# A change to a kernel

A Trainium2 kernel in Tile. Each change is traced through the code before it is run; then its result is given, and at the end why.

## The inputs

From the reference program:

~~~python
D_MODEL = 1024
BATCH = 1
SEQ = 512
DEPTH = 1
CHUNK = 64
Q_BLOCK = 128
SB_HEADS = 8
SB_HEAD_DIM = 64
DA_HEADS = 4
DA_HEAD_DIM = 64
SB_WIDTH = SB_HEADS * SB_HEAD_DIM
DA_WIDTH = DA_HEADS * 2 * DA_HEAD_DIM
IN_WIDTH = 3 * SB_WIDTH + 3 * DA_WIDTH
N_BRANCH = 2
ROPE_THETA = 500000.0
ROPE_DIM = DA_HEAD_DIM // 4
D_FF = ((8 * D_MODEL // 3 + 255) // 256) * 256
EPS = 1e-6
NEG_INF = -1e30
kernel_name = "hybrid_stickbreak_diffattn_gated_block"
_drawn_inputs = setup_inputs
def setup_inputs(seed: int = 0) -> dict:
    key = jax.random.key(seed)
    ks = jax.random.split(key, 20)
    L = DEPTH
    def w(k, shape, fan_in):
        return jax.random.normal(k, shape, jnp.float32) * fan_in ** -0.5
    def gain(k, shape):
        return 1.0 + 0.02 * jax.random.normal(k, shape, jnp.float32)
    return {
        "x": jax.random.normal(ks[0], (BATCH, SEQ, D_MODEL), jnp.float32),
        "g_mix": gain(ks[1], (L, D_MODEL)),
        "w_in": w(ks[2], (L, D_MODEL, IN_WIDTH), D_MODEL),
        "g_q": gain(ks[3], (L, DA_HEAD_DIM)),
        "g_k": gain(ks[4], (L, DA_HEAD_DIM)),
        "lam_q1": 0.1 * jax.random.normal(ks[5], (L, DA_HEAD_DIM), jnp.float32),
        "lam_k1": 0.1 * jax.random.normal(ks[6], (L, DA_HEAD_DIM), jnp.float32),
        "lam_q2": 0.1 * jax.random.normal(ks[7], (L, DA_HEAD_DIM), jnp.float32),
        "lam_k2": 0.1 * jax.random.normal(ks[8], (L, DA_HEAD_DIM), jnp.float32),
        "g_sub": gain(ks[9], (L, 2 * DA_HEAD_DIM)),
        "w_branch_a": w(ks[10], (L, SB_WIDTH, D_MODEL), SB_WIDTH),
        "w_branch_b": w(ks[11], (L, DA_WIDTH, D_MODEL), DA_WIDTH),
        "w_gate": w(ks[12], (L, D_MODEL, N_BRANCH * D_MODEL), D_MODEL),
        "b_gate": 0.02 * jax.random.normal(ks[13], (L, N_BRANCH * D_MODEL), jnp.float32),
        "w_out": w(ks[14], (L, D_MODEL, D_MODEL), D_MODEL),
        "g_ffn": gain(ks[15], (L, D_MODEL)),
        "w_ffn_gate": w(ks[16], (L, D_MODEL, D_FF), D_MODEL),
        "w_ffn_up": w(ks[17], (L, D_MODEL, D_FF), D_MODEL),
        "w_ffn_down": w(ks[18], (L, D_FF, D_MODEL), D_FF),
    }
def setup_inputs(seed=0):
    import zlib
    import numpy as np
    out = dict(_drawn_inputs(seed))
    spreads = {}
    factors = {'g_mix': 2.906,
     'g_q': 5.309,
     'g_k': 6.721,
     'lam_q1': 8.0,
     'lam_k2': 3.501,
     'g_sub': 5.956,
     'b_gate': 8.0,
     'g_ffn': 4.304}
    for name, (base, spread) in spreads.items():
        noise = np.random.default_rng([zlib.crc32(name.encode()), seed]).standard_normal(out[name].shape)
        drawn = base * np.exp(spread * noise) if base else spread * noise
        out[name] = __import__('jax').numpy.asarray(drawn.astype(out[name].dtype))
    for name, factor in factors.items():
        out[name] = (out[name] * factor).astype(out[name].dtype)
    return out
~~~

## The kernel

This version passes the check below.

~~~python
import math
from contextlib import ExitStack
import concourse.bass as bass
import concourse.tile as tile
from concourse import mybir
from concourse.masks import make_identity
from concourse._compat import with_exitstack
F32 = mybir.dt.float32
F32R = mybir.dt.float32r
AF = mybir.ActivationFunctionType
ALU = mybir.AluOpType
AX = mybir.AxisListType
P = 128
S = 512
D = 1024
KT = D // P
NTB = S // P
NF = 22
EPS = 1e-6
LAMBDA_INIT = 0.8 - 0.6 * math.exp(-0.3 * 0)
SCALE = 64 ** -0.5
NEG = -1e30
WARM = 2
DA_ROUNDS, DA_STAG, DA_LEAD = 33, 5, 6
SB_ROUNDS, SB_STAG = 40, 4
@with_exitstack
def block_kernel(
    ctx: ExitStack,
    tc: tile.TileContext,
    xT: bass.AP,
    w_tc: bass.AP,
    w_ct: bass.AP,
    w_gate: bass.AP,
    w_br: bass.AP,
    w_out: bass.AP,
    w_fg: bass.AP,
    w_fu: bass.AP,
    w_dn: bass.AP,
    cols: bass.AP,
    gqk: bass.AP,
    lamv: bass.AP,
    trig: bass.AP,
    out: bass.AP,
):
    nc = tc.nc
    const = ctx.enter_context(tc.tile_pool(name="const", bufs=1))
    wraw = ctx.enter_context(tc.tile_pool(name="wraw", bufs=4))
    wspl = ctx.enter_context(tc.tile_pool(name="wspl", bufs=3))
    blk = ctx.enter_context(tc.tile_pool(name="blk", bufs=77))
    small = ctx.enter_context(tc.tile_pool(name="small", bufs=4))
    psp = ctx.enter_context(tc.tile_pool(name="psp", bufs=8, space=bass.MemoryType.PSUM))
    uid = [0]
    def B(dt=F32, name="b"):
        uid[0] += 1
        return blk.tile([P, S], dt, tag="b", name=f"{name}{uid[0]}")
    def PS(name="ps"):
        uid[0] += 1
        return psp.tile([P, S], F32, tag="ps", name=f"{name}{uid[0]}")
    def f(ap):
        return ap.bitcast(F32)
    def split(h, l, src):
        nc.scalar.copy(out=h, in_=src)
        nc.vector.tensor_tensor(out=l, in0=src, in1=f(h), op=ALU.subtract)
    class Stream:
        AHEAD, SPLIT = 4, 2
        def __init__(self, srcs):
            self.srcs, self.raw, self.hl, self.at = srcs, {}, {}, 0
        def load(self, i):
            if i < len(self.srcs) and i not in self.raw:
                src = self.srcs[i]
                n = src.shape[-1]
                t = wraw.tile([P, 1024], F32, tag="raw", name=f"raw{i}")
                self.raw[i] = (t, n)
                if i >= KT // 2:
                    nc.sync.dma_start(out=t[:, :n], in_=src)
        def split(self, i):
            if i < len(self.srcs) and i not in self.hl:
                self.load(i)
                t, n = self.raw.pop(i)
                h = wspl.tile([P, 1024], F32R, tag="wh", name=f"wh{i}")
                l = wspl.tile([P, 1024], F32R, tag="wl", name=f"wl{i}")
                split(h[:, :n], l[:, :n], t[:, :n])
                self.hl[i] = (h, l)
        def half(self, kt):
            i, sl = kt // 2, slice((kt % 2) * S, (kt % 2 + 1) * S)
            t, _ = self.raw[i]
            if kt % 2 == 0:
                h = wspl.tile([P, 1024], F32R, tag="wh", name=f"wh{i}")
                l = wspl.tile([P, 1024], F32R, tag="wl", name=f"wl{i}")
                self.hl[i] = self.part = (h, l)
            h, l = self.part
            split(h[:, sl], l[:, sl], t[:, sl])
            if kt % 2:
                self.raw.pop(i)
        def next(self):
            i = self.at
            self.at += 1
            if i >= KT // 2:
                for j in range(i, i + self.SPLIT):
                    self.split(j)
            for j in range(i, i + self.AHEAD + 1):
                if j not in self.hl:
                    self.load(j)
            return self.hl.pop(i)
    da_fill = [("v", 0), ("v", 1), ("ct", 0), ("a", 0), ("a", 1), ("a", 2), ("a", 3), ("ct", 1)]
    sb_fill = [("a", 4), ("a", 5), ("b", 0), ("ct", 2), ("a", 6), ("b", 1), ("b", 2), ("ct", 3)]
    sb_fill += [("b", 3), ("b", 4), ("b", 5), ("b", 6), ("b", 7), ("a", 7)]
    srcs = [w_tc[i, c] for i in range(2) for c in range(4)]
    for kind, i in da_fill + sb_fill:
        if kind == "v":
            srcs += [w_tc[2 + i, c] for c in range(4)]
        elif kind == "ct":
            srcs += [w_ct[i], w_ct[4 + i]]
        elif kind == "a":
            srcs.append(w_gate[i])
        else:
            srcs += [w_gate[8 + i], w_br[i, 1]]
    srcs += [w_br[d, 0] for d in range(8)]
    srcs += [w_out[d] for d in range(8)]
    for n in range(NF):
        srcs += [w_fg[n], w_fu[n]]
    for d in range(8):
        srcs += [w_dn[d, :, 0:1024], w_dn[d, :, 1024:2048], w_dn[d, :, 2048:2816]]
    ws = Stream(srcs)
    xts = []
    colt = const.tile([P, 40], F32, name="colt")
    nc.sync.dma_start(out=colt, in_=cols)
    for kt in range(KT):
        t = B(name="xt")
        nc.sync.dma_start(out=t, in_=xT[:, kt])
        xts.append(t)
        ws.load(kt // 2)
        sl = slice((kt % 2) * S, (kt % 2 + 1) * S)
        nc.sync.dma_start(out=ws.raw[kt // 2][0][:, sl], in_=srcs[kt // 2][:, sl])
    g_mix, g_ffn, b_gate, g_sub = colt[:, 0:8], colt[:, 8:16], colt[:, 16:32], colt[:, 32:33]
    gqkt = const.tile([P, 2, 64], F32, name="gqkt")
    nc.sync.dma_start(out=gqkt, in_=gqk)
    trigt = const.tile([P, NTB, 2, 16], F32, name="trigt")
    nc.sync.dma_start(out=trigt, in_=trig)
    lamt = const.tile([P, 4, 64], F32, name="lamt")
    nc.sync.dma_start(out=lamt, in_=lamv)
    ones = const.tile([P, S], F32, name="ones")
    nc.vector.memset(ones, 1.0)
    warm = PS("warm")
    for _ in range(WARM):
        nc.tensor.matmul(out=warm, lhsT=ones[:, 0:P], rhs=ones, start=True, stop=True)
    epst = const.tile([P, 1], F32, name="epst")
    nc.gpsimd.memset(epst, EPS)
    ident = const.tile([P, P], F32, name="ident")
    make_identity(nc, ident)
    hs = []
    def prep(kt):
        h, l = B(F32R, "hh"), B(F32R, "hl")
        nc.scalar.activation(out=h, in_=xts[kt], func=AF.Copy, scale=g_mix[:, kt : kt + 1])
        nc.vector.scalar_tensor_tensor(
            out=l, in0=xts[kt], scalar=g_mix[:, kt : kt + 1], in1=f(h), op0=ALU.mult, op1=ALU.subtract
        )
        hs.append((h, l))
    def mm3(ps, w, a, first, last):
        (wh, wl), (ah, al) = w, a
        nc.tensor.matmul(out=ps, lhsT=wh, rhs=ah, start=first, stop=False)
        nc.tensor.matmul(out=ps, lhsT=wh, rhs=al, start=False, stop=False)
        nc.tensor.matmul(out=ps, lhsT=wl, rhs=ah, start=False, stop=last)
    def proj_tc(pss):
        w = None
        for kt in range(KT):
            if kt >= len(hs):
                prep(kt)
                ws.half(kt)
            if kt % 2 == 0:
                w = ws.next()
            wh, wl = w
            hh, hl = hs[kt]
            wsl = slice((kt % 2) * S, (kt % 2 + 1) * S)
            for i, (hx, wx) in enumerate(((hh, wh), (hl, wh), (hh, wl))):
                for tb in range(NTB):
                    nc.tensor.matmul(
                        out=pss[tb], lhsT=hx[:, tb * P : (tb + 1) * P], rhs=wx[:, wsl],
                        start=(kt == 0 and i == 0), stop=(kt == KT - 1 and i == 2),
                    )
            yield
    def proj_ct(ps, acts, first=True, last=True):
        wh, wl = ws.next()
        n = len(acts)
        for kt in range(n):
            sl = slice(kt * P, (kt + 1) * P)
            mm3(ps, (wh[:, sl], wl[:, sl]), acts[kt], first and kt == 0, last and kt == n - 1)
            if kt % 4 == 3 or kt == n - 1:
                yield
    def drain(gen):
        for _ in gen:
            pass
    def full_tc():
        pss = [PS("pt") for _ in range(NTB)]
        drain(proj_tc(pss))
        return pss
    def full_ct(acts, **kw):
        ps = kw.pop("ps", None) or PS("pc")
        drain(proj_ct(ps, acts, **kw))
        return ps
    pq = full_tc()
    acc = B(name="acc")
    nc.scalar.activation(out=acc, in_=xts[0], func=AF.Square)
    for kt in range(1, KT):
        sq = B(name="xsq")
        nc.scalar.activation(out=sq, in_=xts[kt], func=AF.Square)
        nc.gpsimd.tensor_tensor(out=acc, in0=acc, in1=sq, op=ALU.add)
    def token_sums(ps, off, src):
        for tb in range(NTB):
            nc.tensor.matmul(
                out=ps[:, off + tb : off + tb + 1], lhsT=src[:, tb * P : (tb + 1) * P], rhs=ones[:, 0:1],
                start=True, stop=True,
            )
    def token_rows(ps, cols_):
        for tb in range(NTB):
            nc.tensor.matmul(
                out=ps[:, tb * P : (tb + 1) * P], lhsT=cols_[:, tb : tb + 1].broadcast_to([P, P]), rhs=ident,
                start=True, stop=True,
            )
    pss_ = PS("pss")
    token_sums(pss_, 0, acc)
    rt = const.tile([P, NTB], F32, name="rt")
    nc.scalar.activation(out=rt, in_=pss_[:, 0:NTB], func=AF.Sqrt, scale=1.0 / D, bias=epst)
    nc.vector.reciprocal(out=rt, in_=rt)
    sct = const.tile([P, 2, NTB], F32, name="sct")
    nc.vector.tensor_scalar(out=sct[:, 0], in0=rt, scalar1=SCALE, scalar2=None, op0=ALU.mult)
    nc.vector.tensor_scalar(out=sct[:, 1], in0=rt, scalar1=-SCALE, scalar2=None, op0=ALU.mult)
    def qk_norm(pss, gi):
        sts = small.tile([P, NTB, 8], F32, tag="st", name=f"st{gi}")
        for tb in range(NTB):
            sq = B(name="sq")
            nc.scalar.activation(out=sq, in_=pss[tb], func=AF.Square, scale=rt[:, tb : tb + 1])
            nc.vector.reduce_sum(out=sts[:, tb], in_=sq.rearrange("p (g d) -> p g d", d=64), axis=AX.X)
        nc.scalar.activation(out=sts, in_=sts, func=AF.Sqrt, scale=1.0 / 64, bias=epst)
        nc.vector.reciprocal(out=sts, in_=sts)
        outs = []
        for tb in range(NTB):
            st = sts[:, tb]
            nc.vector.tensor_scalar(out=st, in0=st, scalar1=rt[:, tb : tb + 1], scalar2=None, op0=ALU.mult)
            qn = B(name="qn")
            q3 = qn.rearrange("p (g d) -> p g d", d=64)
            nc.vector.tensor_tensor(
                out=q3, in0=pss[tb].rearrange("p (g d) -> p g d", d=64),
                in1=st.unsqueeze(2).broadcast_to([P, 8, 64]), op=ALU.mult,
            )
            nc.gpsimd.tensor_tensor(
                out=q3, in0=q3, in1=gqkt[:, gi : gi + 1, :].broadcast_to([P, 8, 64]), op=ALU.mult,
            )
            t1 = small.tile([P, 8, 16], F32, tag="t1", name=f"t1{gi}{tb}")
            t2 = small.tile([P, 8, 16], F32, tag="t2", name=f"t2{gi}{tb}")
            cosb = trigt[:, tb, 0:1, :].broadcast_to([P, 8, 16])
            nc.gpsimd.tensor_tensor(out=t1, in0=q3[:, :, 0:16], in1=cosb, op=ALU.mult)
            for hf in range(2):
                o = slice(hf * 8, hf * 8 + 8)
                i = slice(8 - hf * 8, 16 - hf * 8)
                nc.gpsimd.tensor_tensor(
                    out=t2[:, :, o], in0=q3[:, :, i],
                    in1=trigt[:, tb, 1:2, o].broadcast_to([P, 8, 8]), op=ALU.mult,
                )
            nc.gpsimd.tensor_tensor(out=q3[:, :, 0:16], in0=t1, in1=t2, op=ALU.add)
            outs.append(qn)
        return outs
    qn = qk_norm(pq, 0)
    pk = full_tc()
    rbc = const.tile([P, S], F32, name="rbc")
    psr = PS("psr")
    token_rows(psr, rt)
    nc.vector.tensor_copy(out=rbc, in_=psr)
    kn = qk_norm(pk, 1)
    lpr = const.tile([P, 2, 64], F32, name="lpr")
    nc.vector.tensor_tensor(out=lpr, in0=lamt[:, 0:2], in1=lamt[:, 2:4], op=ALU.mult)
    lsum = const.tile([P, 2], F32, name="lsum")
    nc.vector.reduce_sum(out=lsum, in_=lpr, axis=AX.X)
    nc.scalar.activation(out=lsum, in_=lsum, func=AF.Exp)
    nlam = const.tile([P, 1], F32, name="nlam")
    nc.vector.tensor_tensor(out=nlam, in0=lsum[:, 1:2], in1=lsum[:, 0:1], op=ALU.subtract)
    nc.vector.tensor_scalar(out=nlam, in0=nlam, scalar1=-LAMBDA_INIT, scalar2=None, op0=ALU.add)
    gsub = const.tile([P, 1], F32, name="gsub")
    nc.vector.tensor_scalar(out=gsub, in0=g_sub, scalar1=1.0 - LAMBDA_INIT, scalar2=None, op0=ALU.mult)
    vda, vsb, sts_sb = [], [], {}
    o_a, o_b = [None] * 4, [None] * 4
    of = {}
    gA, mB = [None] * 8, [None] * 8
    pending = []
    sig_on = [False]
    def evac_vda(pv):
        for tb in range(NTB):
            h, l = B(F32R, "vh"), B(F32R, "vl")
            rtb = rt[:, tb : tb + 1]
            nc.scalar.activation(out=h, in_=pv[tb], func=AF.Copy, scale=rtb)
            nc.vector.scalar_tensor_tensor(
                out=l, in0=pv[tb], scalar=rtb, in1=f(h), op0=ALU.mult, op1=ALU.subtract
            )
            vda.append((h, l))
    def evac_vsb(pv):
        for tb in range(NTB):
            rtb = rt[:, tb : tb + 1]
            row = []
            for hf in range(2):
                v = B(F32R, "vs")
                v3 = v.rearrange("p (h x) -> p h x", x=P)
                src = pv[tb][:, hf * 256 : (hf + 1) * 256].rearrange("p (h d) -> p h d", d=64)
                nc.scalar.activation(out=v3[:, :, 0:64], in_=src, func=AF.Copy, scale=rtb)
                nc.vector.scalar_tensor_tensor(
                    out=v3[:, :, 64:128], in0=src, scalar=rtb, in1=f(v3[:, :, 0:64]),
                    op0=ALU.mult, op1=ALU.subtract,
                )
                row.append(v)
            vsb.append(row)
    def stack_q(src, g):
        a, b = slice(64 * g, 64 * g + 64), slice(64 - 64 * g, 128 - 64 * g)
        q = B(F32R, "sq")
        nc.scalar.copy(out=q[a], in_=src[a])
        nc.vector.tensor_tensor(out=q[b], in0=src[a], in1=f(q[a]), op=ALU.subtract)
        return q
    def stack_k(src, g):
        a, b = slice(64 * g, 64 * g + 64), slice(64 - 64 * g, 128 - 64 * g)
        kh, kl = B(F32R, "skh"), B(F32R, "skl")
        nc.scalar.copy(out=kh[a], in_=src[a])
        nc.scalar.copy(out=kh[b], in_=src[a])
        for o in (a, b):
            nc.vector.tensor_tensor(out=kl[o], in0=src[a], in1=f(kh[a]), op=ALU.subtract)
        return kh, kl
    UNITS = [(3,), (2, 0), (1,)]
    TOFF = {3: 0, 2: 0, 0: 384, 1: 0}
    def scores(st, unit):
        q, kh, kl = st
        ps = PS("sc")
        for tb in unit:
            w, o = (tb + 1) * P, TOFF[tb]
            nc.tensor.matmul(out=ps[:, o : o + w], lhsT=q[:, tb * P : w], rhs=kh[:, :w], start=True, stop=False)
            nc.tensor.matmul(out=ps[:, o : o + w], lhsT=q[:, tb * P : w], rhs=kl[:, :w], start=False, stop=True)
        return ps
    def transpose_to(ps, off, sb, tiles):
        for tb in range(sb, NTB):
            nc.tensor.transpose(
                out=ps[:, off + (tb - sb) * P : off + (tb - sb + 1) * P],
                in_=tiles[tb][:, sb * P : (sb + 1) * P], identity=ident,
            )
    def attn_tail(tiles, av_mm):
        pa, pb = PS("ta"), PS("tb")
        transpose_to(pa, 0, 0, tiles)
        transpose_to(pb, 0, 1, tiles)
        transpose_to(pb, 384, 3, tiles)
        yield
        ah, al, bh, bl, c = B(F32R, "tah"), B(F32R, "tal"), B(F32R, "tbh"), B(F32R, "tbl"), B(F32R, "tc")
        split(ah, al, pa)
        split(bh, bl, pb)
        pc = PS("tc")
        transpose_to(pc, 0, 2, tiles)
        yield
        split(c[:, 0:256], c[:, 256:512], pc[:, 0:256])
        av = PS("av")
        order = [
            (0, (ah, al)), (1, (bh[:, 0:384], bl[:, 0:384])), (3, (bh[:, 384:512], bl[:, 384:512])),
            (2, (c[:, 0:256], c[:, 256:512])),
        ]
        for i, (sb, t) in enumerate(order):
            av_mm(av[:, sb * P :], sb, t, i == 0, i == NTB - 1)
        yield av
    l1all = const.tile([P, 4 * NTB], F32, name="l1all")
    ssall = const.tile([P, 4 * NTB], F32, name="ssall")
    obs = {}
    def da_head(j):
        pst = []
        for src in (qn, kn):
            ps = PS("qk")
            for tb in range(NTB):
                nc.tensor.transpose(
                    out=ps[:, tb * P : (tb + 1) * P], in_=src[tb][:, j * P : (j + 1) * P], identity=ident
                )
            pst.append(ps)
        yield
        st = [(stack_q(pst[0], g),) + stack_k(pst[1], g) for g in range(2)]
        yield
        pt = {}
        def softmax(unit, sc):
            p = [B(name="p"), B(name="p")]
            for tb in unit:
                w, o = (tb + 1) * P, TOFF[tb]
                m = small.tile([P, 2], F32, tag="m", name=f"m{j}{tb}")
                ls = small.tile([P, 2], F32, tag="ls", name=f"ls{j}{tb}")
                l1 = l1all[:, NTB * j + tb : NTB * j + tb + 1]
                for g in range(2):
                    nc.vector.memset(sc[g][0:64, o + w - 64 : o + w], NEG)
                    nc.vector.reduce_max(out=m[:, g : g + 1], in_=sc[g][:, o : o + w], axis=AX.X)
                nc.vector.tensor_scalar(out=m, in0=m, scalar1=-SCALE, scalar2=None, op0=ALU.mult)
                for g in range(2):
                    nc.scalar.activation(
                        out=p[g][:, o : o + w], in_=sc[g][:, o : o + w], func=AF.Exp, scale=SCALE,
                        bias=m[:, g : g + 1], accum_out=l1 if g == 0 else ls[:, 0:1],
                    )
                nc.vector.reciprocal(out=ls[:, 0:1], in_=ls[:, 0:1])
                nc.vector.scalar_tensor_tensor(
                    out=ls[:, 1:2], in0=ls[:, 0:1], scalar=nlam, in1=l1, op0=ALU.mult, op1=ALU.mult
                )
                nc.vector.scalar_tensor_tensor(
                    out=p[0][:, o : o + w], in0=p[1][:, o : o + w], scalar=ls[:, 1:2], in1=p[0][:, o : o + w],
                    op0=ALU.mult, op1=ALU.add,
                )
                pt[tb] = p[0][:, o : o + w]
        prev = None
        for u in UNITS:
            new = [scores(st[g], u) for g in range(2)]
            if prev:
                softmax(*prev)
            prev = (u, new)
            yield
        softmax(*prev)
        yield
        def av_mm(out, sb, t, first, last):
            vh, vl = vda[sb]
            js = slice(j * P, (j + 1) * P)
            mm3(out, (vh[:, js], vl[:, js]), t, first, last)
        av = None
        for av in attn_tail(pt, av_mm):
            yield
        ob, sq = B(name="ob"), B(name="osq")
        nc.scalar.copy(out=ob, in_=av)
        nc.scalar.activation(out=sq, in_=av, func=AF.Square)
        obs[j] = ob
        yield
        ps = PS("ss")
        token_sums(ps, 0, sq)
        nc.vector.tensor_copy(out=ssall[:, NTB * j : NTB * j + NTB], in_=ps[:, 0:NTB])
    def da_finish():
        nc.vector.tensor_tensor(out=l1all, in0=l1all, in1=l1all, op=ALU.mult)
        nc.vector.tensor_scalar(out=l1all, in0=l1all, scalar1=EPS, scalar2=None, op0=ALU.mult)
        nc.vector.scalar_tensor_tensor(
            out=ssall, in0=ssall, scalar=1.0 / P, in1=l1all, op0=ALU.mult, op1=ALU.add
        )
        nc.scalar.activation(out=ssall, in_=ssall, func=AF.Sqrt)
        nc.vector.reciprocal(out=ssall, in_=ssall)
        yield
        for j in range(4):
            ps = PS("rr")
            token_rows(ps, ssall[:, NTB * j : NTB * j + NTB])
            yield
            ob = obs.pop(j)
            nc.vector.scalar_tensor_tensor(out=ob, in0=ob, scalar=gsub, in1=ps, op0=ALU.mult, op1=ALU.mult)
            h, l = B(F32R, "obh"), B(F32R, "obl")
            split(h, l, ob)
            o_b[j] = (h, l)
    def sb_head(hd):
        pr, g = divmod(hd, 2)
        st = sts_sb.pop(hd)
        at = {}
        def stick(unit, sc):
            beta, om, cum = B(name="be"), B(name="om"), B(name="cu")
            for tb in unit:
                w, o = (tb + 1) * P, TOFF[tb]
                sl = slice(o, o + w)
                nc.scalar.activation(out=om[:, sl], in_=sc[:, sl], func=AF.Sigmoid, scale=sct[:, 1, tb : tb + 1])
                nc.scalar.activation(out=beta[:, sl], in_=sc[:, sl], func=AF.Sigmoid, scale=sct[:, 0, tb : tb + 1])
                for t, fill in ((om, 1.0), (beta, 0.0)):
                    nc.gpsimd.affine_select(
                        out=t[:, o + w - P : o + w], in_=t[:, o + w - P : o + w], pattern=[[-1, P]],
                        compare_op=ALU.is_gt, fill=fill, base=0, channel_multiplier=1,
                    )
                nc.vector.tensor_tensor_scan(
                    out=cum[:, sl][:, ::-1], data0=om[:, sl][:, ::-1], data1=om[:, sl][:, ::-1],
                    initial=1.0, op0=ALU.mult, op1=ALU.bypass,
                )
                nc.vector.tensor_tensor(
                    out=beta[:, o : o + w - 1], in0=beta[:, o : o + w - 1], in1=cum[:, o + 1 : o + w], op=ALU.mult
                )
                at[tb] = beta[:, sl]
        prev = None
        for u in UNITS:
            new = scores(st, u)
            if prev:
                stick(*prev)
            prev = (u, new)
            yield
        stick(*prev)
        yield
        def av_mm(out, sb, t, first, last):
            v = vsb[sb][hd // 4][:, (hd % 4) * P : (hd % 4 + 1) * P]
            nc.tensor.matmul(out=out, lhsT=v, rhs=t[0], start=first, stop=False)
            nc.tensor.matmul(out=out, lhsT=v, rhs=t[1], start=False, stop=last)
        av = None
        for av in attn_tail(at, av_mm):
            yield
        tmp = B(name="tmp")
        nc.scalar.copy(out=tmp[0:64], in_=av[64:128])
        if pr not in of:
            of[pr] = B(name="of")
        nc.vector.tensor_tensor(out=of[pr][64 * g : 64 * g + 64], in0=av[0:64], in1=tmp[0:64], op=ALU.add)
        if g == 1:
            h, l = B(F32R, "oah"), B(F32R, "oal")
            split(h, l, of.pop(pr))
            o_a[pr] = (h, l)
    def gate_sig(t, col):
        nc.scalar.activation(out=t, in_=t, func=AF.Sigmoid, bias=b_gate[:, col : col + 1])
    def gate_evac(ps, col):
        t = B(name="gt")
        nc.vector.tensor_tensor(out=t, in0=ps, in1=rbc, op=ALU.mult)
        if sig_on[0]:
            gate_sig(t, col)
        else:
            pending.append((t, col))
        return t
    late = []
    def flush():
        while late:
            late.pop(0)()
    def filler(units):
        for kind, i in units:
            if kind == "v":
                pv = [PS("pt") for _ in range(NTB)]
                for _ in proj_tc(pv):
                    flush()
                    yield
                late.append(lambda pv=pv, i=i: (evac_vda, evac_vsb)[i](pv))
            elif kind == "ct":
                pq_ = PS("pc")
                for _ in proj_ct(pq_, hs):
                    flush()
                    yield
                def evac_q(pq_=pq_, i=i):
                    sts_sb[2 * i], sts_sb[2 * i + 1] = [(stack_q(pq_, g),) for g in range(2)]
                late.append(evac_q)
                pk_ = PS("pc")
                for _ in proj_ct(pk_, hs):
                    flush()
                    yield
                def evac_k(pk_=pk_, i=i):
                    kf = B(name="kf")
                    nc.vector.tensor_tensor(out=kf, in0=pk_, in1=rbc, op=ALU.mult)
                    for g in range(2):
                        sts_sb[2 * i + g] += stack_k(kf, g)
                late.append(evac_k)
            elif kind == "a":
                ps = PS("pc")
                for _ in proj_ct(ps, hs):
                    flush()
                    yield
                def evac_a(ps=ps, i=i):
                    gA[i] = gate_evac(ps, i)
                late.append(evac_a)
            else:
                ps = PS("pc")
                for _ in proj_ct(ps, hs):
                    flush()
                    yield
                def evac_g(ps=ps, i=i):
                    mB[i] = gate_evac(ps, 8 + i)
                late.append(evac_g)
                pb = PS("pc")
                for _ in proj_ct(pb, o_b):
                    flush()
                    yield
                def evac_b(pb=pb, i=i):
                    nc.vector.tensor_tensor(out=mB[i], in0=mB[i], in1=pb, op=ALU.mult)
                late.append(evac_b)
    def n_units(units):
        return sum({"v": 8, "ct": 4, "a": 2, "b": 3}[k] for k, _ in units)
    def drive(gens, units, rounds, active_max, stagger, lead=0):
        total = n_units(units)
        fill = filler(units)
        gens, act, done, r = list(gens), [], lead, 0
        for _ in range(lead):
            next(fill)
        while gens or act:
            am = active_max(done)
            while gens and len(act) < am and (not act or act[-1][1] >= stagger):
                act.append([gens.pop(0), 0])
            for e in list(act):
                e[1] += 1
                if next(e[0], "end") == "end":
                    act.remove(e)
            r += 1
            while done < lead + (total - lead) * r / rounds:
                done += 1
                if next(fill, "end") == "end":
                    break
        print("rounds", r, "filled", done, "of", total)
        for _ in fill:
            pass
        flush()
    drive([da_head(j) for j in range(4)], da_fill, DA_ROUNDS, lambda d: 1 if d < 17 else 2, DA_STAG, DA_LEAD)
    sig_on[0] = True
    def sb_gens():
        return [sb_head(h) for h in range(8)]
    def first():
        yield from da_finish()
        for t, col in pending:
            gate_sig(t, col)
    drive([first()] + sb_gens(), sb_fill, SB_ROUNDS, lambda d: 2, SB_STAG)
    mg = []
    for d in range(8):
        ps = full_ct(o_a)
        nc.vector.tensor_tensor(out=gA[d], in0=gA[d], in1=ps, op=ALU.mult)
        nc.vector.tensor_tensor(out=gA[d], in0=gA[d], in1=mB[d], op=ALU.add)
        h, l = B(F32R, "mh"), B(F32R, "ml")
        split(h, l, gA[d])
        mg.append((h, l))
    x2, h2 = [], []
    acc = None
    for d in range(8):
        xr = B(name="xr")
        nc.sync.dma_start(out=xr, in_=xT[:, d])
        ps = full_ct(mg)
        nc.vector.tensor_tensor(out=xr, in0=ps, in1=xr, op=ALU.add)
        x2.append(xr)
        h, l = B(F32R, "h2h"), B(F32R, "h2l")
        gc = g_ffn[:, d : d + 1]
        nc.scalar.activation(out=h, in_=xr, func=AF.Copy, scale=gc)
        nc.vector.scalar_tensor_tensor(out=l, in0=xr, scalar=gc, in1=f(h), op0=ALU.mult, op1=ALU.subtract)
        h2.append((h, l))
        sq = B(name="x2s")
        nc.scalar.activation(out=sq, in_=xr, func=AF.Square)
        if acc is None:
            acc = sq
        else:
            nc.gpsimd.tensor_tensor(out=acc, in0=acc, in1=sq, op=ALU.add)
    r2 = B(name="r2")
    r2c = const.tile([P, NTB], F32, name="r2c")
    ff = []
    for n in range(NF):
        pg = full_ct(h2)
        if n == 0:
            pn = PS("pn2")
            token_sums(pn, 0, acc)
            nc.scalar.activation(out=r2c, in_=pn[:, 0:NTB], func=AF.Sqrt, scale=1.0 / D, bias=epst)
            nc.vector.reciprocal(out=r2c, in_=r2c)
        pu = full_ct(h2)
        if n == 0:
            pr2 = PS("pr2")
            token_rows(pr2, r2c)
            nc.vector.tensor_copy(out=r2, in_=pr2)
        t1, t2 = B(name="t1"), B(name="t2")
        nc.vector.tensor_tensor(out=t1, in0=pg, in1=r2, op=ALU.mult)
        nc.scalar.activation(out=t1, in_=t1, func=AF.Silu)
        nc.vector.tensor_tensor(out=t2, in0=pu, in1=r2, op=ALU.mult)
        nc.gpsimd.tensor_tensor(out=t1, in0=t1, in1=t2, op=ALU.mult)
        h, l = B(F32R, "fh"), B(F32R, "fl")
        split(h, l, t1)
        ff.append((h, l))
    for d in range(8):
        ps = full_ct(ff[0:8], last=False)
        full_ct(ff[8:16], ps=ps, first=False, last=False)
        full_ct(ff[16:22], ps=ps, first=False, last=True)
        nc.vector.tensor_tensor(out=x2[d], in0=ps, in1=x2[d], op=ALU.add)
        nc.sync.dma_start(out=out[d * P : (d + 1) * P, :], in_=x2[d])
def kernel(**inputs):
    import numpy as np
    import concourse.bacc as bacc
    from concourse.bass_utils import run_bass_kernel_spmd
    a = {k: np.asarray(v) for k, v in inputs.items()}
    C = np.ascontiguousarray
    def ct(w):
        k, n = w.shape
        return C(w.reshape(k // P, P, n // P, P).transpose(2, 1, 0, 3)).reshape(n // P, P, k)
    x = a["x"].reshape(S, D)
    w_in = a["w_in"][0]
    sq, sk, sv, dq, dk, dv = (w_in[:, i * 512 : (i + 1) * 512] for i in range(6))
    w_tc = np.stack(
        [C(w.reshape(4, 2, P, 512).transpose(0, 2, 1, 3)).reshape(4, P, 1024) for w in (dq, dk, dv, sv)]
    )
    col = lambda v: C(v.reshape(-1, P).T)
    cols = np.zeros((P, 40), np.float32)
    cols[:, 0:8] = col(a["g_mix"][0])
    cols[:, 8:16] = col(a["g_ffn"][0])
    cols[:, 16:32] = col(a["b_gate"][0])
    cols[:, 32] = a["g_sub"][0]
    pos = np.arange(S, dtype=np.float32)
    inv = (np.float32(500000.0) ** (-np.arange(0, 16, 2, dtype=np.float32) / np.float32(16))).astype(np.float32)
    ang = (pos[:, None] * inv[None, :]).astype(np.float32)
    cos, sin = np.cos(ang).astype(np.float32), np.sin(ang).astype(np.float32)
    trig = np.stack([np.concatenate([cos, cos], 1), np.concatenate([-sin, sin], 1)], 1)
    trig = C(trig.reshape(NTB, P, 2, 16).transpose(1, 0, 2, 3))
    wa, wb = ct(a["w_branch_a"][0]), ct(a["w_branch_b"][0])
    arrays = {
        "xT": C(x.T.reshape(KT, P, S).transpose(1, 0, 2)),
        "w_tc": w_tc,
        "w_ct": ct(np.concatenate([sq, sk], 1)),
        "w_gate": ct(a["w_gate"][0]),
        "w_br": np.stack([wa, wb], 1),
        "w_out": ct(a["w_out"][0]),
        "w_fg": ct(a["w_ffn_gate"][0]),
        "w_fu": ct(a["w_ffn_up"][0]),
        "w_dn": ct(a["w_ffn_down"][0]),
        "cols": cols,
        "gqk": C(np.broadcast_to(np.stack([a["g_q"][0], a["g_k"][0]])[None], (P, 2, 64))),
        "lamv": C(
            np.broadcast_to(
                np.stack([a["lam_q1"][0], a["lam_q2"][0], a["lam_k1"][0], a["lam_k2"][0]])[None], (P, 4, 64)
            )
        ),
        "trig": trig,
    }
    nc = bacc.Bacc("TRN2", target_bir_lowering=False, num_devices=1)
    args = [
        nc.dram_tensor(f"{k}_dram", v.shape, mybir.dt.from_np(v.dtype), kind="ExternalInput").ap()
        for k, v in arrays.items()
    ]
    args.append(nc.dram_tensor("out_dram", (D, S), F32, kind="ExternalOutput").ap())
    with tile.TileContext(nc) as tc:
        block_kernel(tc, *args)
    r = run_bass_kernel_spmd(nc, [{f"{k}_dram": v for k, v in arrays.items()}], core_ids=[0])
    return C(r.results[0]["out_dram"].T).reshape(1, S, D)
~~~

## The check

Each version is built for the chip and then run in the instruction-level simulator with its race detector on. The run must end, and the outputs must be finite and agree with the reference within bounds. A version can fail by a data race, a semaphore race, a deadlock, NaN or inf, wrong values, a read of memory that it has not written, or a refusal by the build. The simulator fills memory that was never written with NaN and refuses most reads of bytes that still belong to an earlier tile. Tile gives a tile its slot at its first write; tiles of one tag take their slots in the order in which the code first writes them, while other ready work may be reordered; a deadlock over slots is found when the kernel is built.

## Change 1, to the kernel above

~~~diff
--- before.py
+++ after.py
@@ -696,7 +696,7 @@
         for k, v in arrays.items()
     ]
     args.append(nc.dram_tensor("out_dram", (D, S), F32, kind="ExternalOutput").ap())
-    with tile.TileContext(nc) as tc:
+    with tile.TileContext(nc, linearize=True) as tc:
         block_kernel(tc, *args)
     r = run_bass_kernel_spmd(nc, [{f"{k}_dram": v for k, v in arrays.items()}], core_ids=[0])
     return C(r.results[0]["out_dram"].T).reshape(1, S, D)
~~~

### Trace

1. There is one hunk. `tile.TileContext(nc)` becomes `tile.TileContext(nc, linearize=True)`. No tile, shape, bank, tag, operand or index is edited. What can change is the order in which the traced instructions are scheduled, for every pool: `raw` (4 slots), `wh`/`wl` (3 each), `b` (77), `ps` (8), and the small tags.

2. The body of the option is not printed. By its name, the traced instructions form one line in written order, so none may be placed before an earlier one. The unmodified version lets other ready work be reordered. The question is whether any first write needs a slot that only a later-written instruction frees. In written order such a write can never be placed.

3. Arithmetic first: could a fixed order alter values? The dataflow is the same, and a linear order only adds ordering. Accumulation groups such as `start=(kt == 0 and i == 0)` keep the order in which they are written. No value, race or uninitialised-read fault arises from the order itself. That suspicion closes on the unchanged lines.

4. Next, the `raw` slots in the opening loads. `for kt in range(KT)` calls `ws.load(kt // 2)` and then writes `ws.raw[kt // 2][0][:, sl]` by DMA. After kt = 0..7, raw0, raw1, raw2 and raw3 have all been first written. `wraw` has `bufs=4`, so no slot is free.

5. First trip of `proj_tc` for `pq`, kt = 0. `prep(0)` runs, then `ws.half(0)`: i = 0, slice 0:512. It allocates wh0 and wl0 and calls `split(h[:, sl], l[:, sl], t[:, sl])`, which reads only the first half of raw0. `if kt % 2: self.raw.pop(i)` is not taken, and the second half of raw0 still has a reader to come.

6. Still in kt = 0, `if kt % 2 == 0: w = ws.next()`. Here i = 0 and `self.at` becomes 1. `i >= KT // 2` is 0 >= 4, false, so there is no split. Then `for j in range(i, i + self.AHEAD + 1)` gives j = 0..4. j = 0 is in `hl`; j = 1, 2, 3 are already in `raw`, so `load` does nothing. j = 4 is not in `raw`: `load(4)` creates raw4, and because `if i >= KT // 2` holds for 4 it traces `nc.sync.dma_start(out=t[:, :n], in_=src)`. This is the fifth first write under tag `raw`.

7. Which slot can raw4 take? raw0 is next read by `ws.half(1)`, slice 512:1024, at kt = 1. That is written after the DMA of raw4 and after the 12 matmuls of kt = 0. raw1 is read by half(2) and half(3), raw2 by half(4) and half(5), raw3 by half(6) and half(7), all later. So no tile of the tag has had its last reader when the DMA's turn comes.

8. Does the unmodified order escape this? The DMA is on the sync queue, while `half(1)` runs on ScalarE and VectorE, with its data already in raw0. Those splits are ready and do not depend on raw4, so they may be scheduled ahead of the waiting DMA; raw0 is then released. With a linear order the splits stand behind the DMA, and the DMA stands behind the release that needs the splits. That is a cycle, and it is met in the first `proj_tc` trip.

9. Does the steady state do the same? At i = 4, `split(4)` and `split(5)` come first, popping both; then loads cover 6, 7 and 8. At most three raw tiles stay outstanding, so the steady state fits four slots. The fault belongs to the opening half-tile path.

10. PSUM has a similar place. In `filler`, a "v" unit leaves its four `pt` tiles in `late`; the second "v" unit writes four new ones in its first `proj_tc` step before `flush()` runs. That is 8 of 8 `ps` slots, while `da_head` can hold `sc` tiles whose `softmax` is written a round later. Depending on the round, this is a second spot needing later-written readers to run first. The exact round was not counted; the raw fault precedes it.

11. Weighing: races, wrong values and NaN are closed by step 3. Step 8 is certain wherever the option means written order, and it is found when slots are assigned, at the build. The remaining doubt is only what the unseen option does, for instance if it constrained order per engine alone. The forecast is a slot deadlock on tag `raw` at the DMA of raw4.

Verdict before the run: it deadlocks (chance of passing: 7 in 100).

### Result

The version deadlocked.

~~~text
DeadlockException: Deadlock detected!
Tile raw4_133 (needed by I-134, InstDMACopy from kernel.py::75) is waiting for a slot of tag 'raw' of pool 'wraw' (bufs=4); all of that tag's slots are held by raw0_77, raw1_84, raw2_91, raw3_98.
If the tiles on a line above must be live at the same time, raise bufs= for their tag or give some of them another tag.
  line 699, in kernel: with tile.TileContext(nc, linearize=True) as tc:
~~~

## Trying a fix

Steps 6 to 8 found this: raw4_133, needed by I-134, meets bufs=4 held by raw0_77, raw1_84, raw2_91 and raw3_98. The load must wait until a written split empties a slot. Step 10's PSUM place needs the same, so flush() moves ahead of those matmuls.

~~~diff
--- before.py
+++ after.py
@@ -100,5 +100,5 @@
                     self.split(j)
             for j in range(i, i + self.AHEAD + 1):
-                if j not in self.hl:
+                if j not in self.hl and len(self.raw) < self.AHEAD:
                     self.load(j)
             return self.hl.pop(i)
@@ -508,4 +508,5 @@
         for kind, i in units:
             if kind == "v":
+                flush()
                 pv = [PS("pt") for _ in range(NTB)]
                 for _ in proj_tc(pv):
~~~

raw4 now loads at kt = 2, after both halves of raw0; no more than four raw tiles are ever outstanding. The early flush leaves four pt tiles plus at most four sc tiles, exactly the eight PSUM slots. Counted in written order, tag b peaks near 72 of 77, and wh and wl need two of three. SBUF does not grow. The doubt is the exact fit, should linearize free a slot later than its last written reader. Chance of passing: 83 in 100.

The patched version passed the check.

The pass confirms that the written line can be scheduled with `linearize=True` kept and `bufs` unchanged; the patched version was not run on a chip. The patch cures the fault, putting off the loads of raw4 to raw7 by one call of `next` each and giving up the delayed evacuation across the second "v" unit. The `flush()` hunk was not tested alone. "near 72 of 77" is a loose bound: recounted, the peak is 68, at `n` = 20 in the feed-forward loop.

## Why change 1 failed

Under a fixed written order, a first write needs a slot that is unused or whose tile's last use is already written. The message and the code give this rule; the option's body is not printed. Before the change, `half(1)` could be placed ahead of the waiting DMA, so raw0 was released first. The patched gate `len(self.raw) < self.AHEAD` supplies the same order in the written program, since at each gated load every tile that has left `raw` already has its splits written.

On a chip. The build stops while the instructions are being ordered, so no program exists and nothing reaches a chip.

The trace in hindsight. The real cause was reached: steps 6 to 8 decided it and hold.

Step 2 guessed the option's meaning from its name, and step 11 left per-engine order open; the result settles that the ScalarE and VectorE splits could not pass the sync DMA.

Step 10's second spot can be counted. The filler's ninth step falls in round 3, when `da_head(0)` has just written its first two `sc` tiles. With four old and four new `pt` tiles that asks for ten of eight slots in written order. The build stopped before reaching it, and the patched version removes it, so no message confirms it.

To carry over. When a change forces written order on a Tile kernel, check each first write that finds all of its tag's `bufs` slots taken: the last use of one of the tiles that hold them must be written before it.
